# A change to a kernel

A Trainium2 kernel in Tile. Each change is traced through the code before it is run; then its result is given, and at the end why.

## The inputs

From the reference program:

~~~python
D_MODEL = 1024
BATCH = 1
SEQ = 256
DEPTH = 1
ATTN_HEADS = 6
ATTN_HEAD_DIM = 64
ATTN_WIDTH = ATTN_HEADS * ATTN_HEAD_DIM
MOBA_BLOCK = 256
MOBA_TOPK = 3
MOBA_QUERY_CHUNK = 64
SSD_HEADS = 6
SSD_HEAD_DIM = 64
SSD_WIDTH = SSD_HEADS * SSD_HEAD_DIM
SSD_GROUPS = 2
SSD_STATE = 128
SSD_CONV = 4
SSD_CHUNK = 128
XBC_WIDTH = SSD_WIDTH + 2 * SSD_GROUPS * SSD_STATE
POOL_WINDOWS = (2, 4, 8, 16)
POOL_GROUPS = len(POOL_WINDOWS)
POOL_GROUP_DIM = 64
POOL_WIDTH = POOL_GROUPS * POOL_GROUP_DIM
MIX_WIDTH = ATTN_WIDTH + SSD_WIDTH + POOL_WIDTH
IN_PROJ_WIDTH = 3 * ATTN_WIDTH + SSD_WIDTH + XBC_WIDTH + SSD_HEADS + POOL_WIDTH
FFN_HIDDEN = ((8 * D_MODEL // 3 + 255) // 256) * 256
NORM_EPS = 1e-6
NEG_INF = -1e30
CTX_LEN = 256
GRID_W = 64
N_HEADS = 8
HEAD_DIM = 64
D_ATTN = N_HEADS * 2 * HEAD_DIM
D_HYENA = D_MODEL
SHORT_CONV = 3
FILTER_EMB = 33
FILTER_ORDER = 64
DECAY_TARGET = 1e-2
FAST_DECAY_PCT = 0.3
SLOW_DECAY_PCT = 1.5
D_FF = 2816
ROPE_THETA = 10000.0
def setup_inputs(seed=0):
    out = dict(first_inputs(seed))
    for name, value in second_inputs(seed + 1).items():
        if name != "x":
            out[name + "_2"] = value
    return out
def setup_inputs(seed=0):
    import zlib
    import numpy as np
    out = dict(_drawn_inputs(seed))
    spreads = {}
    factors = {'conv_b': 3.688,
     'b_ada_2': 3.528,
     'norm_g_2': 4.758,
     'hy_conv_b_2': 8.0,
     'filt_b1_2': 6.502,
     'filt_b2_2': 5.885,
     'filt_b3_2': 4.794,
     'filt_freq_2': 8.0,
     'lambda_k1_2': 8.0,
     'subln_g_2': 8.0}
    for name, (base, spread) in spreads.items():
        noise = np.random.default_rng([zlib.crc32(name.encode()), seed]).standard_normal(out[name].shape)
        drawn = base * np.exp(spread * noise) if base else spread * noise
        out[name] = jnp.asarray(drawn.astype(out[name].dtype))
    for name, factor in factors.items():
        out[name] = (out[name] * factor).astype(out[name].dtype)
    return out
~~~

## The kernel

This version passes the check below. Parts that the changes do not touch are left out, as marked.

~~~python
import math
from contextlib import ExitStack
import numpy as np
import concourse.bass as bass
import concourse.tile as tile
import concourse.bacc as bacc
from concourse import mybir
from concourse.bass_utils import run_bass_kernel_spmd
F32 = mybir.dt.float32
F32R = mybir.dt.float32r
I32 = mybir.dt.int32
AF = mybir.ActivationFunctionType
OP = mybir.AluOpType
AX = mybir.AxisListType
T = 256
DM = 1024
HID1 = 2816
HID2 = 2816
EPS = 1e-6
NEG = -1e30
LAM_INIT = 0.8 - 0.6 * math.exp(-0.3 * 0)
CHUNK = 256
WIN_BLOCKS = ([("xbc", i) for i in range(7)] + [("z", i) for i in range(3)] + [("p", i) for i in range(2)]
              + [("q", i) for i in range(3)] + [("k", i) for i in range(3)])
WIN_START = {"q": 0, "k": 384, "v": 768, "z": 1152, "xbc": 1536, "dt": 2432, "p": 2438}
def groups_of(npairs, per):
    out = []
    i = 0
    while i < npairs:
        n = min(per, npairs - i)
        out.append((i, n))
        i += n
    return out
class Cols:
    def __init__(self):
        self.n = 0
        self.at = {}
    def add(self, name, n):
        self.at[name] = (self.n, n)
        self.n += n
PARAMS = Cols()
for _name, _n in (("norm_ffn", 8), ("norm_g", 48), ("b_ada", 72),
                  ("conv_w", 28), ("conv_b", 7), ("ssd_norm", 3), ("pool_scale", 2), ("d_skip", 3),
                  ("hy_w", 72), ("hy_b", 24), ("hy_bias", 8), ("fb1", 1), ("fb2", 1), ("fb3", 1),
                  ("ffreq", 1), ("dt_bias", 6), ("a_log", 6), ("subln", 128)):
    PARAMS.add(_name, _n)
def cols(v):
    v = np.asarray(v, dtype=np.float32).reshape(-1, 128)
    return v.T
def rows(v):
    v = np.asarray(v).reshape(1, -1)
    return np.broadcast_to(v, (128, v.shape[1]))
def pad128(v):
    out = np.zeros((128, 1), np.float32)
    out[:v.shape[0], 0] = v
    return out
def kblocks(w):
    k, n = w.shape
    return w.reshape(k // 128, 128, n).transpose(1, 0, 2)
def chunked(w, width=CHUNK):
    k, n = w.shape
    return np.ascontiguousarray(
        w.reshape(k // 128, 128, n // width, width).transpose(2, 1, 0, 3))
def wide(w):
    k, n = w.shape
    return np.ascontiguousarray(
        w.reshape(2, k // 256, 128, n // 512, 512).transpose(3, 0, 2, 1, 4))
def down_groups(w, groups):
    return np.concatenate([wide(w[p0 * 256:(p0 + n) * 256]).reshape(-1) for p0, n in groups])
CAT_ORDER = (4, 5, 6, 7, 3, 0, 1, 2)
# ... lines 71 to 130 left out
def prep(i):
# ... lines 132 to 137 left out
    p = {
        "norm_ffn": cols(g["norm_ffn"]),
        "norm_g": cols(g["norm_g_2"]), "b_ada": cols(g["b_ada_2"]),
        "conv_w": cols(g["conv_w"]), "conv_b": cols(g["conv_b"]), "ssd_norm": cols(g["ssd_norm"]),
        "pool_scale": cols(g["pool_scale"]), "d_skip": cols(np.repeat(g["d_skip"].reshape(-1), 64)),
        "hy_w": cols(g["hy_conv_w_2"]), "hy_b": cols(g["hy_conv_b_2"]), "hy_bias": cols(g["hy_bias_2"]),
        "fb1": pad128(g["filt_b1_2"][0]), "fb2": pad128(g["filt_b2_2"][0]), "fb3": pad128(np.tile(g["filt_b3_2"][0], 2)),
        "ffreq": pad128(np.tile(g["filt_freq_2"][0], 2)), "dt_bias": rows(g["dt_bias"]), "a_log": rows(g["a_log"]),
# ... lines 146 to 155 left out
    a["w_v1"] = np.ascontiguousarray(kblocks(np.concatenate([w_in[:, 1024:1152], w_in[:, 2432:2438]], axis=1)))
    pw = np.zeros((128, 2, 128), np.float32)
    for q in range(4):
        o = 64 * (q % 2)
        pw[o:o + 64, q // 2, o:o + 64] = g["pool_w"][0, q]
    a["pool_w"] = pw
    a["w_out"] = wide(g["w_out"][0].reshape(8, 128, DM)[list(CAT_ORDER)].reshape(DM, DM))
    a["w_gu"] = chunked(g["w_gate_up"][0])
# ... lines 164 to 178 left out
def body(ctx, tc, A, out, dbg=None):
    nc = tc.nc
    V, S, P, PE = nc.vector, nc.scalar, nc.gpsimd, nc.tensor
    dbg = dbg or {}
    cst = ctx.enter_context(tc.tile_pool(name="cst", bufs=1))
    wp = ctx.enter_context(tc.tile_pool(name="wp", bufs=1))
    big = ctx.enter_context(tc.tile_pool(name="big", bufs=1))
    tmp = ctx.enter_context(tc.tile_pool(name="tmp", bufs=1))
    psp = ctx.enter_context(tc.tile_pool(name="psp", bufs=1, space=bass.MemoryType.PSUM))
    NB8 = 13
    def view(t, shape):
        n = 1
        for d_ in shape[1:]:
            n *= d_
        v = t[0:shape[0], 0:n]
        if len(shape) == 3:
            v = v.rearrange("p (a b) -> p a b", a=shape[1])
        elif len(shape) == 4:
            v = v.rearrange("p (a b c) -> p a b c", a=shape[1], b=shape[2])
        elif len(shape) == 5:
            v = v.rearrange("p (a b c d) -> p a b c d", a=shape[1], b=shape[2], c=shape[3])
        return v
    def new(pool, cap, shape, dt, name, tag, bufs):
        return view(pool.tile([128, cap], dt, name=name, tag=tag, bufs=bufs), shape)
    def s8(name, shape, dt=F32):
        return new(big, 2048, shape, dt, name, "s8", NB8)
    def t2(name, shape, dt=F32):
        return new(tmp, 512, shape, dt, name, "t2", 6)
    def t1(name, shape, dt=F32):
        return new(tmp, 256, shape, dt, name, "t1", 6)
    def stat_acc(name):
        return new(tmp, 256, [128, T], F32, name, "stat", 1)
    def tiny(name, shape):
        return new(tmp, 16, shape, F32, name, "tiny", 16)
    def mm_ps(name, shape):
        return new(psp, 512, shape, F32, name, "mm", 4)
    def sm_ps(name, shape):
        return new(psp, 512, shape, F32, name, "sm", 4)
    def show(name, ap):
        if name in dbg:
            nc.sync.dma_start(dbg[name], ap)
    def f(ap):
        return ap.bitcast(F32)
    x = s8("x", [128, 2, DM])
    ident = cst.tile([128, 128], F32, name="ident")
    prm = cst.tile([128, PARAMS.n], F32, name="prm")
    gmix = cst.tile([128, 8], F32, name="gmix")
    for tb in range(2):
        for c in range(2):
            nc.sync.dma_start(x[:, tb, c * 512:c * 512 + 512], A["x"][tb, :, c * 512:c * 512 + 512])
        if tb == 0:
            nc.sync.dma_start(ident, A["ident"])
            nc.sync.dma_start(gmix, A["gmix"])
    def pc(name, j=0, n=1):
        o, _ = PARAMS.at[name]
        return prm[:, o + j:o + j + n]
    ones = cst.tile([128, 128], F32, name="ones")
    V.memset(ones, 1.0)
    def split(src, hi, lo, eng=None):
        S.copy(hi, src)
        (eng or V).tensor_tensor(lo, src, f(hi), op=OP.subtract)
    def chunk(src, kb, w, eng=None, parts=2):
        raw = new(wp, 2048, [128, kb, w], F32, "raw", "raw", 3)
# ... lines 242 to 257 left out
        def get(k, c0, c1):
            i, kk = (0, k) if k < h0 else (1, k - h0)
            return his[i][:, kk, c0:c1], los[i][:, kk, c0:c1]
        return get
    def flat(name, off, kb, w=CHUNK):
        src = A[name]
        return bass.AP(tensor=src.tensor, offset=src.offset + off, ap=[[kb * w, 128], [w, kb], [1, w]])
    def mm3(ps, wpair, xpair, first, last):
        wh, wl = wpair
        xh, xl = xpair
        PE.matmul(ps, wh, xh, start=first, stop=False)
        PE.matmul(ps, wh, xl, start=False, stop=False)
        return PE.matmul(ps, wl, xh, start=False, stop=last)
    def fm_block(ps, get, c0, hh, hl, ks):
        for n, k in enumerate(ks):
            mm = mm3(ps, get(k, c0, c0 + 128), (hh(k), hl(k)), n == 0, n == len(ks) - 1)
        return mm
    def fm_pair(items, hh, hl, ks):
        for n, k in enumerate(ks):
            for ps, get, c0 in items:
                mm3(ps, get(k, c0, c0 + 128), (hh(k), hl(k)), n == 0, n == len(ks) - 1)
    def tm_block(ps, get, w, hh, hl, tb, ks):
        t0 = tb * 128
        for n, k in enumerate(ks):
            wh, wl = get(k, 0, w)
            xh, xl = hh(k)[:, t0:t0 + 128], hl(k)[:, t0:t0 + 128]
            PE.matmul(ps, xh, wh, start=n == 0, stop=False)
            PE.matmul(ps, xh, wl, start=False, stop=False)
            PE.matmul(ps, xl, wh, start=False, stop=n == len(ks) - 1)
    def wide_part(ps, get, hh, hl, tb, k0, n, first, last):
        t0 = tb * 128
        for i in range(n):
            wh, wl = get(i, 0, 512)
            xh, xl = hh(k0 + i)[:, t0:t0 + 128], hl(k0 + i)[:, t0:t0 + 128]
            PE.matmul(ps, xh, wh, start=first and i == 0, stop=False)
            PE.matmul(ps, xh, wl, start=False, stop=False)
            PE.matmul(ps, xl, wh, start=False, stop=last and i == n - 1)
    def kb_of(t):
        return lambda k: t[:, k, :]
    def rsqrt(y, m, n):
        mh = tiny("mh", [128, n])
        q = tiny("nq", [128, n])
        V.tensor_scalar(y.bitcast(I32), m.bitcast(I32), -0.5, 1597463007.0, op0=OP.mult, op1=OP.add)
        V.tensor_scalar(mh, m, -0.5, None, op0=OP.mult)
        for _ in range(3):
            V.tensor_tensor(q, y, y, op=OP.mult)
            V.tensor_tensor(q, q, mh, op=OP.mult)
            V.scalar_tensor_tensor(y, q, 1.5, y, op0=OP.add, op1=OP.mult)
    def sumsq(dst, src, eng=None):
        n = src.shape[-1]
        jk = new(tmp, 512, [128, n], F32, "jq", "t2", 6) if n <= 512 else wada("jq", [128, n])
        if eng is V:
            V.scalar_tensor_tensor(jk, src, 1.0, src, op0=OP.mult, op1=OP.mult, accum_out=dst)
        else:
            S.activation(jk, src, AF.Square, accum_out=dst)
    def rstd(parts, scale=None):
        k = parts.shape[1]
        m = tiny("m", [128, k])
# ... lines 316 to 318 left out
        col = [slice(j, j + 1) for j in range(k)]
        if scale is None:
            for j, c in enumerate(col):
                V.tensor_scalar(m[:, c], parts[:, j, 0:1], parts[:, j, 1:2], EPS * DM, op0=OP.add, op1=OP.add)
        else:
            for j, c in enumerate(col):
                V.tensor_scalar(m[:, c], parts[:, j, 0:1], parts[:, j, 1:2], scale[:, c], op0=OP.add, op1=OP.mult)
            for j, c in enumerate(col):
                V.tensor_scalar(m[:, c], m[:, c], scale[:, c], EPS * DM, op0=OP.mult, op1=OP.add)
        V.tensor_scalar(y.bitcast(I32), m.bitcast(I32), -0.5, 1597463007.0 + 5 * 2 ** 23, op0=OP.mult, op1=OP.add)
        V.tensor_scalar(mh, m, -0.5 / DM, None, op0=OP.mult)
# ... lines 330 to 335 left out
    def by_token(src, r, share=()):
        xn = s8("xn", [128, 2, DM])
        for tb in range(2):
            for c in range(2):
                cs = slice(c * 512, c * 512 + 512)
                if tb == 1 and c in share:
                    V.tensor_scalar(xn[:, tb, cs], src[:, tb, cs], r[tb], None, op0=OP.mult)
                else:
                    S.activation(xn[:, tb, cs], src[:, tb, cs], AF.Copy, scale=r[tb])
        return xn
    def halves(r):
        return [r[:, tb:tb + 1] for tb in range(2)]
    def turn(src, p, ps=None, tbs=(0, 1)):
        if ps is None:
            ps = sm_ps("tr", [128, 2, T])
        for i in range(2):
            b = 2 * p + i
            for tb in tbs:
                PE.transpose(ps[:, i, tb * 128:tb * 128 + 128], src[:, tb, b * 128:b * 128 + 128], ident)
        return ps
    def scaled(ps, p, gcol, shift, hi, lo):
        if shift is None:
            for i in range(2):
                S.activation(hi(2 * p + i), ps[:, i], AF.Copy, scale=gcol(2 * p + i))
                V.scalar_tensor_tensor(lo(2 * p + i), ps[:, i], gcol(2 * p + i), f(hi(2 * p + i)),
                                       op0=OP.mult, op1=OP.subtract)
            return
        t = t2("nt", [128, 2, T])
        for i in range(2):
            b = 2 * p + i
            S.activation(t[:, i], ps[:, i], AF.Identity, bias=shift(b), scale=gcol(b))
            V.tensor_copy(hi(b), t[:, i])
            V.tensor_tensor(lo(b), t[:, i], f(hi(b)), op=OP.subtract)
    def to_features(src, gcol, shift, hi, lo, apart=False):
        if apart:
            ps = [turn(src, p, None, (0,)) for p in range(4)]
        for p in range(4):
            scaled(turn(src, p, ps[p], (1,)) if apart else turn(src, p), p, gcol, shift, hi, lo)
    grows = nc.dram_tensor("grows", [4, DM], F32, kind="Internal").ap()
    def row_of(dst, col, i):
        nc.sync.dma_start(bass.AP(tensor=grows.tensor, offset=grows.offset + i * DM, ap=[[1, 128], [128, 8]]), col)
        nc.sync.dma_start(dst, bass.AP(tensor=grows.tensor, offset=grows.offset + i * DM, ap=[[0, 128], [1, DM]]))
    def bcast_tok(r):
        ps = sm_ps("rb", [128, T])
        for j in range(2):
            b = t1("rbc", [128, 128])
            V.tensor_copy(b, r[:, j:j + 1].to_broadcast([128, 128]))
            PE.matmul(ps[:, j * 128:j * 128 + 128], b, ident, start=True, stop=True)
        return ps
    def pair_new(nm):
        return s8(nm + "h", [128, 8, T], F32R), s8(nm + "l", [128, 8, T], F32R)
    def wada(name, shape):
        return new(tmp, DM, shape, F32, name, "wada", 3)
    hh, hl = pair_new("hx")
    K8 = list(range(8))
    HH, HL = kb_of(hh), kb_of(hl)
# ... lines 392 to 403 left out
    mod = cst.tile([128, 72], F32, name="mod")
    modc = cst.tile([128, 40], F32, name="modc")
    def ada(j0, j1):
        for c in range(j0, j1):
            w = wada("wada", [128, DM])
            nc.sync.dma_start(w, A["w_ada"][c])
            if c < 40:
                jk = wada("jk", [128, DM])
                V.scalar_tensor_tensor(jk, w, 1.0, cc[:, 1], op0=OP.mult, op1=OP.mult, accum_out=modc[:, c:c + 1])
            V.scalar_tensor_tensor(w, w, 1.0, cc[:, 0], op0=OP.mult, op1=OP.mult, accum_out=mod[:, c:c + 1])
    kscr = nc.dram_tensor("kscr", [128, 4, DM], F32, kind="Internal").ap()
    fs = cst.tile([128, 8], F32, name="fsum")
    def hyena_filter():
# ... lines 417 to 427 left out
        MAGIC = 12582912.0
        for l in range(3):
            M_ = 128 if l == 2 else 64
            wl_ = fw[0:kk, 2:4].rearrange("p a b -> p (a b)") if l == 2 else fw[0:kk, l]
            ps = sm_ps("fm", [M_, T])
            PE.matmul(ps, wl_, cur[0:kk], start=True, stop=True)
            y = t1("fy", [M_, T])
            V.tensor_scalar(y, ps, pc(("fb1", "fb2", "fb3")[l])[0:M_], pc("ffreq")[0:M_], op0=OP.add, op1=OP.mult)
            n = t1("fn", [M_, T])
            V.tensor_scalar(n, y, 1.0 / (2 * math.pi), MAGIC, op0=OP.mult, op1=OP.add)
            V.tensor_scalar(n, n, MAGIC, None, op0=OP.subtract)
            for cst_ in (C1, C2, C3):
                V.scalar_tensor_tensor(y, n, -cst_, y, op0=OP.mult, op1=OP.add)
# ... lines 441 to 455 left out
        for hf in range(2):
# ... lines 457 to 459 left out
            for tb in range(2):
                dec = t2("dec", [128, 512])
                nc.sync.dma_start(dec, A["decay"][:, tb, cs])
                for i in range(2):
                    ps = sm_ps("pf", [128, 512])
                    PE.matmul(ps, (cur, cud)[i][:, tb * 128:tb * 128 + 128], fw4[:, cs], start=True, stop=True)
                    V.tensor_tensor(fsd[:, i, tb], ps, dec, op=OP.mult)
# ... lines 467 to 471 left out
                yield
            psn = sm_ps("psn", [128, 4])
            for c in range(4):
                for tb in range(2):
# ... lines 476 to 482 left out
        for hf, fsd in enumerate(fsds):
            cs = slice(hf * 512, hf * 512 + 512)
            for i in range(2):
                parts = []
                for par in (i, 1 - i):
                    ps = sm_ps("ks", [128, 512])
                    PE.matmul(ps, tf[:, 2 * par + i], fsd[:, i, par], start=True, stop=True)
                    kt = t2("kt", [128, 512])
# ... lines 491 to 493 left out
                P.tensor_tensor(ks, parts[0], parts[1], op=OP.add)
                P.tensor_tensor(parts[0], parts[0], parts[1], op=OP.subtract)
                for m, k_ in enumerate((ks, parts[0])):
                    nc.sync.dma_start(kscr[:, 2 * i + m, cs], k_)
# ... lines 498 to 509 left out
    def evac_win(ps, items):
        for j, (nm, i) in enumerate(items):
            src = ps[j]
            if nm == "xbc":
                u_ = t1("xu", [128, T])
                V.tensor_tensor(u_, src, rb0, op=OP.mult)
                src = u_
                t = t1("cv", [128, T])
                S.activation(t, src, AF.Identity, bias=pc("conv_b", i), scale=pc("conv_w", 3 * 7 + i))
                for k in range(3):
                    d = 3 - k
                    V.scalar_tensor_tensor(t[:, d:], src[:, :T - d], pc("conv_w", k * 7 + i), t[:, d:],
                                           op0=OP.mult, op1=OP.add)
                S.activation(xc[:, i], t, AF.Silu)
            elif nm == "q":
                V.scalar_tensor_tensor(qk1[:, i], src, 0.125, rb0, op0=OP.mult, op1=OP.mult)
            elif nm == "k":
                V.tensor_tensor(qk1[:, 3 + i], src, rb0, op=OP.mult)
            elif nm == "p":
                V.tensor_tensor(pl[:, i, 16:], src, rb0, op=OP.mult)
            else:
                V.tensor_tensor(z1[:, i], src, rb0, op=OP.mult)
                S.activation(z1[:, i], z1[:, i], AF.Silu)
    win_mm = {}
    def win_chunk(c):
        get = chunk(A["w_in"][c], 8, 256, (None, P if c in (1,2,3,4,5,6,7,8,) else None)) if c else get0
        if c == 0:
            ps = [mm_ps("win", [128, T]) for _ in range(2)]
            fm_pair([(ps[ob], get, ob * 128) for ob in range(2)], HH, HL, K8)
        else:
            ps = mm_ps("win", [128, 2, T])
            ps = [ps[:, ob] for ob in range(2)]
            for ob in range(2):
                mm = fm_block(ps[ob], get, ob * 128, HH, HL, K8)
            win_mm[c] = mm.ins
        evac_win(ps, WIN_BLOCKS[2 * c:2 * c + 2])
    def v_chunk(nm, w):
        getv = chunk(A[nm], 8, w, (None, P))
        ps = mm_ps("p" + nm, [128, 2, w])
        for tb in range(2):
            tm_block(ps[:, tb], getv, w, HH, HL, tb, K8)
        return ps
    def bc6(ap):
        return ap[:, None, :].to_broadcast([128, 2, 6])
    win_chunk(0)
    tri = cst.tile([128, 128], F32, name="tri")
    smask = cst.tile([128, 128], F32, name="smask")
    amask = cst.tile([128, 256], F32, name="amask")
    rope = cst.tile([128, 2, T], F32, name="rope")
    win_chunk(1)
    next(filt)
    win_chunk(2)
    ps = v_chunk("w_v1", 134)
    nc.sync.dma_start(tri, A["tri"])
    nc.sync.dma_start(smask, A["smask"])
    for tb in range(2):
        S.activation(v1[:, tb, 256:384], ps[:, tb, 0:128], AF.Copy, scale=r0[:, tb:tb + 1])
        V.scalar_tensor_tensor(dtr[:, tb], ps[:, tb, 128:134], r0[:, tb:tb + 1], pc("dt_bias", 0, 6),
                               op0=OP.mult, op1=OP.add)
    win_chunk(3)
    win_chunk(4)
    ab = tiny("ab", [128, 2, 6])
    V.scalar_tensor_tensor(ab, dtr, -1.0, dtr, op0=OP.mult, op1=OP.min)
    S.activation(ab, ab, AF.Exp)
    al = tiny("al", [128, 6])
    S.activation(al, pc("a_log", 0, 6), AF.Exp)
    den = tiny("den", [128, 2, 6])
    V.tensor_scalar(den, ab, 2.0, None, op0=OP.add)
    V.reciprocal(den, den)
    V.tensor_tensor(ab, ab, den, op=OP.mult)
    s2_ = tiny("s2", [128, 2, 6])
    V.tensor_tensor(s2_, ab, ab, op=OP.mult)
    pol = tiny("pol", [128, 2, 6])
    V.tensor_scalar(pol, s2_, 2.0 / 17, None, op0=OP.mult)
    for kk in (15, 13, 11, 9, 7, 5, 3):
        V.scalar_tensor_tensor(pol, pol, 2.0 / kk, s2_, op0=OP.add, op1=OP.mult)
    V.scalar_tensor_tensor(pol, pol, 2.0, ab, op0=OP.add, op1=OP.mult)
    dt = tiny("dt", [128, 2, 6])
    V.scalar_tensor_tensor(dt, dtr, 0.0, pol, op0=OP.max, op1=OP.add)
    dta = tiny("dta", [128, 2, 6])
    V.scalar_tensor_tensor(dta, dt, -1.0, bc6(al), op0=OP.mult, op1=OP.mult)
    ps = sm_ps("acu", [128, 2, 6])
    for c in range(2):
        with tc.issue_after(win_mm[4]):
            PE.matmul(ps[:, c], tri, dta[:, c], start=True, stop=True)
    acum = tiny("acum", [128, 2, 6])
    V.tensor_copy(acum, ps)
    ps = sm_ps("tot", [128, 6])
    PE.matmul(ps, ones, dta[:, 0], start=True, stop=True)
    dend = tiny("dend", [128, 6])
    V.tensor_tensor(dend, ps, acum[:, 0], op=OP.subtract)
    S.activation(dend, dend, AF.Exp)
    ssb = s8("ssb", [128, 2048])
    xdt = [ssb[:, 384 * i:384 * i + 384].rearrange("p (a b) -> p a b", a=6) for i in range(2)]
    xdd = ssb[:, 768:1152].rearrange("p (a b) -> p a b", a=6)
    prev = ssb[:, 1152:1536].rearrange("p (a b) -> p a b", a=6)
    GT = ssb[:, 1536:2048].rearrange("p (a b) -> p a b", a=4)
    for c in range(2):
        ps = sm_ps("xT", [128, 6, 64])
        for b in range(3):
            PE.transpose(ps[:, 2 * b:2 * b + 2].rearrange("p a c -> p (a c)"), xc[:, b, c * 128:c * 128 + 128], ident)
        V.tensor_tensor(xdt[c], ps, dt[:, c, :, None].to_broadcast([128, 6, 64]), op=OP.mult)
    V.tensor_tensor(xdd, xdt[0], dend[:, :, None].to_broadcast([128, 6, 64]), op=OP.mult)
    ps = sm_ps("bT", [128, 2, 128])
    for g in range(2):
        PE.transpose(ps[:, g], xc[:, 3 + g, 0:128], ident)
    bT = t1("bT", [128, 2, 128])
    S.copy(bT, ps)
    ps = sm_ps("stt", [128, 6, 64])
    for g in range(2):
        PE.matmul(ps[:, 3 * g:3 * g + 3].rearrange("p a c -> p (a c)"), bT[:, g],
                  xdd[:, 3 * g:3 * g + 3].rearrange("p a c -> p (a c)"), start=True, stop=True)
    S.copy(prev, ps)
    ps = sm_ps("G", [128, 4, 128])
    for g in range(2):
        for c in range(2):
            PE.matmul(ps[:, 2 * g + c], xc[:, 3 + g, c * 128:c * 128 + 128], xc[:, 5 + g, c * 128:c * 128 + 128],
                      start=True, stop=True)
    S.copy(GT, ps)
    def ssd_decay(h):
        g = h // 3
        psa = sm_ps("psa", [128, 2, 128])
        for c in range(2):
            db = t1("db", [128, 128])
            V.tensor_copy(db, dta[:, c, h:h + 1].to_broadcast([128, 128]))
            PE.matmul(psa[:, c], db, tri, start=True, stop=True)
        M = t2("M", [128, 3, 128])
        S.activation(M[:, 2], psa[:, 1], AF.Exp)
        for c in range(2):
            V.scalar_tensor_tensor(M[:, c], psa[:, c], acum[:, c, h:h + 1], smask, op0=OP.subtract, op1=OP.add)
        S.activation(M[:, 0:2], M[:, 0:2], AF.Exp)
        V.tensor_tensor(M[:, 2], M[:, 2], xc[:, 5 + g, 128:256], op=OP.mult)
        V.tensor_tensor(M[:, 0:2], M[:, 0:2], GT[:, 2 * g:2 * g + 2], op=OP.mult)
        return M
    Ms = {0: ssd_decay(0)}
    for b in range(3):
        psy = sm_ps("psy", [128, T])
        for hh_ in range(2):
            h = 2 * b + hh_
            o = 64 * hh_
            if h < 5:
                Ms[h + 1] = ssd_decay(h + 1)
            M = Ms.pop(h)
            PE.matmul(psy[o:o + 64, 0:128], xdt[0][:, h], M[:, 0], start=True, stop=True)
            PE.matmul(psy[o:o + 64, 128:256], xdt[1][:, h], M[:, 1], start=True, stop=False)
            PE.matmul(psy[o:o + 64, 128:256], prev[:, h], M[:, 2], start=False, stop=True)
        V.scalar_tensor_tensor(xc[:, b], xc[:, b], pc("d_skip", b), psy, op0=OP.mult, op1=OP.add)
    next(filt)
    win_chunk(5)
    next(filt)
    csrc = A["cc"]
    nc.sync.dma_start(cc, bass.AP(tensor=csrc.tensor, offset=csrc.offset, ap=[[0, 128], [DM, 2], [1, DM]]))
    S.activation(cc, cc, AF.Silu)
    nc.sync.dma_start(amask, A["amask"])
    nc.sync.dma_start(rope, A["rope"])
    ch, cl = pair_new("cat")
    gsel = cst.tile([128, 3, 2], F32, name="gsel")
    V.memset(gsel, 0.0)
    V.memset(gsel[:, 0, 0:1], 1.0)
    V.memset(gsel[0:64, 1, 0:1], 1.0)
    V.memset(gsel[64:128, 1, 1:2], 1.0)
    V.memset(gsel[:, 2, 1:2], 1.0)
    ys = z1
    sq = wada("ysq", [128, 3, T])
    for b in range(3):
        V.tensor_tensor(ys[:, b], xc[:, b], z1[:, b], op=OP.mult)
        S.activation(sq[:, b], ys[:, b], AF.Square)
    ps = sm_ps("gst", [128, 2, 2])
    for tb in range(2):
        for b in range(3):
            PE.matmul(ps[:, tb], sq[:, b, tb * 128:tb * 128 + 128], gsel[:, b], start=b == 0, stop=b == 2)
    m = tiny("m", [128, 2, 2])
    V.tensor_scalar(m, ps, 1.0 / 192, EPS, op0=OP.mult, op1=OP.add)
    r = tiny("r", [128, 2, 2])
    rsqrt(r.rearrange("p a b -> p (a b)"), m.rearrange("p a b -> p (a b)"), 4)
    rbs = []
    for tb in range(2):
        RB = t2("RB", [128, 2, 192])
        V.tensor_copy(RB, r[:, tb, :, None].to_broadcast([128, 2, 192]))
        rbs.append(RB.rearrange("p a b -> p (a b)"))
    for b in range(3):
        ps = sm_ps("rbg", [128, T])
        for tb in range(2):
            PE.matmul(ps[:, tb * 128:tb * 128 + 128], rbs[tb][:, b * 128:b * 128 + 128], ident, start=True, stop=True)
        t = t1("nt", [128, T])
        V.scalar_tensor_tensor(t, ys[:, b], pc("ssd_norm", b), ps, op0=OP.mult, op1=OP.mult)
        split(t, ch[:, 3 + b], cl[:, 3 + b])
    pinv = t2("pinv", [128, 2, T])
    nc.sync.dma_start(pinv, A["pinv"])
    pw = cst.tile([128, 2, 128], F32, name="pw")
    nc.sync.dma_start(pw, A["pool_w"])
    A0, A1 = plm[:, 1], plm[:, 2]
    D = slice(16, 16 + T)
    def sh(n):
        return slice(16 - n, 16 + T - n)
    P.tensor_tensor(A0[:, :, D], pl[:, :, D], pl[:, :, sh(1)], op=OP.add)
    P.tensor_tensor(A1[64:128, 0, D], A0[64:128, 0, D], A0[64:128, 0, sh(2)], op=OP.add)
    P.tensor_tensor(A1[:, 1, D], A0[:, 1, D], A0[:, 1, sh(2)], op=OP.add)
    P.tensor_copy(A1[0:64, 0, D], A0[0:64, 0, D])
    P.tensor_tensor(A0[:, 1, D], A1[:, 1, D], A1[:, 1, sh(4)], op=OP.add)
    P.tensor_tensor(A1[64:128, 1, D], A0[64:128, 1, D], A0[64:128, 1, sh(8)], op=OP.add)
    P.tensor_copy(A1[0:64, 1, D], A0[0:64, 1, D])
    P.tensor_tensor(A1[:, :, D], A1[:, :, D], pinv, op=OP.mult)
    P.tensor_tensor(A1[:, :, D], A1[:, :, D], pl[:, :, D], op=OP.subtract)
    for b in range(2):
        ps = sm_ps("pp", [128, T])
        PE.matmul(ps, pw[:, b], A1[:, b, D], start=True, stop=True)
        S.activation(ch[:, 6 + b], ps, AF.Copy, scale=pc("pool_scale", b))
        V.scalar_tensor_tensor(cl[:, 6 + b], ps, pc("pool_scale", b), f(ch[:, 6 + b]), op0=OP.mult, op1=OP.subtract)
    for c in (6, 7, 8):
        win_chunk(c)
    ps = v_chunk("w_v0", 256)
    for tb in range(2):
        S.activation(v1[:, tb, 0:256], ps[:, tb], AF.Copy, scale=r0[:, tb:tb + 1])
    def att_soft(h):
        b, o = h // 2, 64 * (h % 2)
        sc = sm_ps("sc", [128, 3, 128])
        PE.matmul(sc[:, 0], qk1[o:o + 64, b, 0:128], qk1[o:o + 64, 3 + b, 0:128], start=True, stop=True)
        PE.matmul(sc[:, 1:3].rearrange("p a c -> p (a c)"), qk1[o:o + 64, b, 128:256], qk1[o:o + 64, 3 + b, :],
                  start=True, stop=True)
        sm = t2("sm", [128, 3, 128])
        nm = tiny("nm", [128, 2])
        ssum = tiny("ssum", [128, 2])
        for i, (c0, c1) in enumerate(((1, 3), (0, 1))):
            w = sm[:, c0:c1].rearrange("p a c -> p (a c)")
            V.tensor_tensor(w, sc[:, c0:c1].rearrange("p a c -> p (a c)"), amask[:, 128 * i:256], op=OP.add)
            V.tensor_reduce(nm[:, i:i + 1], w, axis=AX.X, op=OP.max, negate=True)
            S.activation(w, w, AF.Exp, bias=nm[:, i:i + 1], accum_out=ssum[:, i:i + 1])
        V.reciprocal(ssum, ssum)
        for i, (c0, c1) in enumerate(((1, 3), (0, 1))):
            w = sm[:, c0:c1].rearrange("p a c -> p (a c)")
            if i:
                V.tensor_scalar(w, w, ssum[:, i:i + 1], None, op0=OP.mult)
            else:
                S.mul(w, w, ssum[:, i:i + 1])
        return sm
    Ps = {0: att_soft(0)}
    for b in range(3):
        po = sm_ps("po", [128, T])
        for hh_ in range(2):
            h = 2 * b + hh_
            o = 64 * hh_
            if h < 5:
                Ps[h + 1] = att_soft(h + 1)
            next(filt, None)
            sm = Ps.pop(h)
            pt = sm_ps("pt", [128, 3, 128])
            for i in range(3):
                PE.transpose(pt[:, i], sm[:, i], ident)
            PT = t2("PT", [128, 3, 128])
            S.copy(PT, pt)
            PE.matmul(po[o:o + 64, :], v1[:, 0, h * 64:h * 64 + 64], PT[:, 0:2].rearrange("p a c -> p (a c)"),
                      start=True, stop=False)
            PE.matmul(po[o:o + 64, 128:256], v1[:, 1, h * 64:h * 64 + 64], PT[:, 2], start=False, stop=True)
        split(po, ch[:, b], cl[:, b])
    show("cat_h", f(ch))
    show("cat_l", f(cl))
    CH, CL = (lambda i: ch[:, CAT_ORDER[i]]), (lambda i: cl[:, CAT_ORDER[i]])
    sq1 = tiny("sq1", [128, 2, 2])
    hh, hl = pair_new("hf")
    HFH, HFL = kb_of(hh), kb_of(hl)
    wps = {(c, tb): mm_ps("wo", [128, 512]) for c in range(2) for tb in range(2)}
    for half in range(2):
        for c in range(2):
            get = chunk(A["w_out"][c, half], 4, 512, (V, P))
            for tb in range(2):
                wide_part(wps[c, tb], get, CH, CL, tb, 4 * half, 4, half == 0, half == 1)
                if half:
                    d = x[:, tb, c * 512:c * 512 + 512]
                    V.tensor_tensor(d, d, wps[c, tb], op=OP.add)
                    sumsq(sq1[:, tb, c:c + 1], d)
    show("x1", x)
    xn = by_token(x, halves(rstd(sq1)), (0, 1))
    for _ in range(5):
        next(filt, None)
    to_features(xn, lambda b: pc("norm_ffn", b), None, HFH, HFL)
    for _ in filt:
        pass
    show("fs", fs)
    def up_single(h_, wname, npairs, p, hid, q, eng):
        SH, SL = h_
        ga = chunk(A[wname][p], 8, 256, eng if p == 0 else None)
        ua = chunk(A[wname][npairs + p], 8, 256, eng if p == 0 else None)
        pg = mm_ps("pg", [128, 2, T])
        pu = mm_ps("pu", [128, 2, T])
        if p == 0:
            for ob in range(2):
                fm_pair([(pg[:, ob], ga, ob * 128), (pu[:, ob], ua, ob * 128)], SH, SL, K8)
        else:
            for ps, get in ((pg, ga), (pu, ua)):
                for ob in range(2):
                    fm_block(ps[:, ob], get, ob * 128, SH, SL, K8)
        a = new(tmp, 512, [128, 2, T], F32, "sg", "sg", 2)
        S.activation(a, pg, AF.Silu)
        ins = V.tensor_tensor(a, a, pu, op=OP.mult)
        split(a, hid[q // 2][:, q % 2, 0], hid[q // 2][:, q % 2, 1])
        return ins
    def up_joint(jh, jl, wname, npairs, p, hid, q):
        ga = chunk(A[wname][p], 8, 256)
        ua = chunk(A[wname][npairs + p], 8, 256)
        pg = [mm_ps("pg", [128, 512]) for _ in range(2)]
        pu = [mm_ps("pu", [128, 512]) for _ in range(2)]
        if p == 0:
            for s_ in (1, 0):
                cs = slice(s_ * T, s_ * T + T)
                SH, SL = (lambda k: jh(k)[:, cs]), (lambda k: jl(k)[:, cs])
                for ob in range(2):
                    fm_pair([(pg[ob][:, cs], ga, ob * 128), (pu[ob][:, cs], ua, ob * 128)], SH, SL, K8)
        else:
            for ps, get in ((pg, ga), (pu, ua)):
                for ob in range(2):
                    fm_block(ps[ob], get, ob * 128, jh, jl, K8)
        for ob in range(2):
            a = new(tmp, 512, [128, 512], F32, "sg", "sg", 2)
            S.activation(a, pg[ob], AF.Silu)
            ins = V.tensor_tensor(a, a, pu[ob], op=OP.mult)
            split(a, hid[q][:, 0, ob], hid[q][:, 1, ob])
        return ins
    def piece(wdn, off, n, c, half, eng=None):
        return chunk(flat(wdn, off + (2 * c + half) * n * 128 * 512, n, 512), n, 512, eng)
    def down(wdn, off, kb, streams, first, last, tail=False, eng=None, ahead={}):
        n = kb // 2
        def load(c, half, eng=None):
            return ahead.get((c, half)) or piece(wdn, off, n, c, half, eng)
        if tail:
            (h_, l_), sink = streams[0]
            ps = {(c, tb): mm_ps("pd", [128, 512]) for c in range(2) for tb in range(2)}
            for c in range(2):
                get = load(c, 0)
                for tb in range(2):
                    wide_part(ps[c, tb], get, h_, l_, tb, 0, n, True, False)
            gets = [load(c, 1) for c in range(2)]
            for tb in range(2):
                for c in range(2):
                    wide_part(ps[c, tb], gets[c], h_, l_, tb, n, n, False, True)
                    sink(ps[c, tb], c, tb, first, last)
            return
        for c in range(2):
            ps = {(i, tb): mm_ps("pd", [128, 512]) for i in range(len(streams)) for tb in range(2)}
            for half in range(2):
                get = load(c, half, eng if c == 1 else None)
                for i, ((h_, l_), sink) in enumerate(streams):
                    for tb in range(2):
                        wide_part(ps[i, tb], get, h_, l_, tb, half * n, n, half == 0, half == 1)
                        if half:
                            sink(ps[i, tb], c, tb, first, last)
    def ffn_single(h_, wup, wdn, npairs, groups, sink, each=None, hook=None, tail=False, eng=None):
        off = 0
        for gi, (p0, n) in enumerate(groups):
            hid = [s8("hid", [128, 2, 2, 2, T], F32R) for _ in range((n + 1) // 2)]
            for q in range(n):
                ins = up_single(h_, wup, npairs, p0 + q, hid, q, eng)
                if each:
                    with tc.issue_after(ins.ins):
                        each(p0 + q)
            acc = (lambda k: hid[k // 4][:, (k // 2) % 2, 0, k % 2], lambda k: hid[k // 4][:, (k // 2) % 2, 1, k % 2])
            last = gi == len(groups) - 1
            if last and hook:
                hook()
            down(wdn, off, 2 * n, [(acc, sink)], gi == 0, last, tail and last)
            off += 2 * n * 128 * DM
    ADA1 = (1, 1, 2, 1, 2, 1, 2, 1, 2, 1, 2)
    ADA2 = (5, 6, 6, 6, 6, 6, 6, 6, 6, 3, 0)
    acc_ = [0]
    def ada_next(n):
        j0, j1 = acc_[0], acc_[0] + n
        if n == 0:
            return
        ada(j0, j1)
        acc_[0] = j1
        V.tensor_tensor(mod[:, j0:j1], mod[:, j0:j1], pc("b_ada", j0, n), op=OP.add)
        if j0 < 40:
            j1 = min(j1, 40)
            V.tensor_tensor(modc[:, j0:j1], modc[:, j0:j1], pc("b_ada", j0, j1 - j0), op=OP.add)
    def a_col(nm, m_, sc_, g_):
        t = cst.tile([128, 8], F32, name=nm)
        V.scalar_tensor_tensor(t, m_[:, 8 * sc_:8 * sc_ + 8], 1.0, pc("norm_g", 8 * g_, 8), op0=OP.add, op1=OP.mult)
        return lambda b: t[:, b:b + 1]
    def sh_col(m_, k):
        return lambda b: m_[:, 8 * k + b:8 * k + b + 1]
    def g_col(nm, m_, k, g_, half):
        t = cst.tile([128, 8], F32, name=nm)
        V.scalar_tensor_tensor(t, m_[:, 8 * k:8 * k + 8], 0.5 if half else 1.0, pc("norm_g", 8 * g_, 8),
                               op0=OP.mult, op1=OP.mult)
        return t
    cx = s8("ctx", [128, 2, DM])
    for tb in range(2):
        nc.sync.dma_start(cx[:, tb], A["ctx"][tb])
    joint = []
    def jpart(i, s_):
        return lambda k: joint[2 * i + k // 4][:, k % 4, s_ * T:s_ * T + T]
    def ctx_norm():
        joint.extend(s8("j", [128, 4, 512], F32R) for _ in range(4))
        sq = tiny("sqc", [128, 2, 2])
        for tb in range(2):
            for c in range(2):
                sumsq(sq[:, tb, c:c + 1], cx[:, tb, c * 512:c * 512 + 512])
        to_features(by_token(cx, halves(rstd(sq))), a_col("Ac0", modc, 1, 0), sh_col(modc, 0), jpart(0, 1), jpart(1, 1))
    sq2, sq2g = tiny("sq2", [128, 2, 2]), tiny("sq2g", [128, 2, 2])
    fin = {}
    def sink1(ps, c, tb, first, last):
        cs = slice(c * 512, c * 512 + 512)
        d = x[:, tb, cs]
        V.tensor_tensor(d, d, ps, op=OP.add)
        if last:
            if not fin:
                fin["g"] = s8("gfin", [128, 2048])[:, 0:DM]
                src = A["gfin"]
                nc.sync.dma_start(fin["g"], bass.AP(tensor=src.tensor, offset=src.offset, ap=[[0, 128], [1, DM]]))
                fin["x"] = s8("xg", [128, 2, DM])
            g = fin["x"][:, tb, cs]
            V.tensor_tensor(g, d, fin["g"][:, cs], op=OP.mult)
            sumsq(sq2[:, tb, c:c + 1], d)
            sumsq(sq2g[:, tb, c:c + 1], g)
    ffn_single((HFH, HFL), "w_gu", "w_dn", HID1 // 256, GRP1, sink1,
               each=lambda p: ada_next(ADA1[p]), hook=ctx_norm)
    show("x2", x)
    xg = fin["x"]
    r1 = rstd(sq2)
    r12 = rstd(sq2g, r1)
    V.tensor_tensor(r12, r12, r1, op=OP.mult)
    to_features(by_token(xg, halves(r12), (0, 1)), a_col("Ax0", mod, 1, 0), sh_col(mod, 0), jpart(0, 0), jpart(1, 0))
    for tb in range(2):
        S.activation(x[:, tb], xg[:, tb], AF.Copy, scale=r1[:, tb:tb + 1])
    show("xs", x)
    def post_norm(acc, r, res, tb, to=None, sqn=None, eng=None):
        for c in range(2):
            cs = slice(c * 512, c * 512 + 512)
            d = res[:, tb, cs]
            V.scalar_tensor_tensor(d, acc[:, tb, cs], r, d, op0=OP.mult, op1=OP.add)
            if to is not None:
                nc.sync.dma_start(to[tb, :, cs], d)
            if sqn is not None:
                sumsq(sqn[:, tb, c:c + 1], d, eng)
    def next_input(acc, sq, res, acol, scol, h_, apart=False):
        sqn = tiny("sqn", [128, 2, 2])
        if apart:
            r = [rstd(sq[:, tb:tb + 1]) for tb in range(2)]
            rn = []
            for tb in range(2):
                post_norm(acc, r[tb], res, tb, None, sqn, (V, None)[tb])
                rn.append(rstd(sqn[:, tb:tb + 1]))
        else:
            r = halves(rstd(sq))
            for tb in range(2):
                post_norm(acc, r[tb], res, tb, None, sqn)
            rn = halves(rstd(sqn))
        to_features(by_token(res, rn, (0,) if apart else (0, 1)), acol, scol, kb_of(h_[0]), kb_of(h_[1]), apart)
    def into_mixer(nm, acc, sq, res, m_):
        h_ = pair_new("hm" + nm)
        next_input(acc, sq, res, a_col("A2" + nm, m_, 4, 2), sh_col(m_, 3), h_)
        return h_
# ... lines 962 to 964 left out
        def sink(ps, c, tb, first, last):
            cs = slice(c * 512, c * 512 + 512)
            d = acc[:, tb, cs]
            if first:
                S.copy(d, ps)
            else:
                V.tensor_tensor(d, d, ps, op=OP.add)
            if last:
                sumsq(sq[:, tb, c:c + 1], d)
                V.tensor_tensor(d, d, row()[:, cs], op=OP.mult)
# ... lines 975 to 1006 left out
    HH, HL, CHH, CHL = kb_of(hh), kb_of(hl), kb_of(hch), kb_of(hcl)
# ... lines 1008 to 1015 left out
    nlam = cst.tile([128, 1], F32, name="nlam")
    V.scalar_tensor_tensor(nlam, lam[:, 0:1], -1.0, lam[:, 1:2], op0=OP.mult, op1=OP.add)
    V.tensor_scalar(nlam, nlam, LAM_INIT, None, op0=OP.subtract)
    sg = cst.tile([128, 128], F32, name="sg8")
    V.tensor_scalar(sg, pc("subln", 0, 128), 1.0 - LAM_INIT, None, op0=OP.mult)
    def rotate(dst, ps, scale, eng):
        w = wada("rot", [128, 2, 2, T])
        src, sw = w[:, 0], w[:, 1]
        if scale is None:
            S.copy(src, ps)
        else:
            S.mul(src, ps, scale)
        V.stream_shuffle(sw, src, [(i + 16) % 32 for i in range(32)])
        eng.tensor_tensor(sw, sw, rope[:, None, 1, :].to_broadcast([128, 2, T]), op=OP.mult)
        eng.tensor_tensor(src, src, rope[:, None, 0, :].to_broadcast([128, 2, T]), op=OP.mult)
        eng.tensor_tensor(dst, src, sw, op=OP.add)
# ... lines 1032 to 1034 left out
        ps = mm_ps("pq", [128, 2, T])
# ... lines 1036 to 1038 left out
    LOW, HIGH = slice(0, 64), slice(64, 128)
    def proj_kv(c):
        kk = s8("kk", [128, 2, 2, 2 * T], F32R)
        get = chunk(A["w_in2"][16 + c], 8, 256)
        def stack(src, c0):
            d0, d1 = kk[:, 0, :, c0:c0 + T], kk[:, 1, :, c0:c0 + T]
            S.copy(d0[LOW], src[LOW])
            V.tensor_tensor(d0[HIGH], src[LOW], f(d0[LOW]), op=OP.subtract)
            S.copy(d1[HIGH], src[HIGH])
            V.tensor_tensor(d1[LOW], src[HIGH], f(d1[HIGH]), op=OP.subtract)
        ps = mm_ps("pk", [128, 2, T])
        for ob in range(2):
# ... lines 1051 to 1054 left out
        ps = mm_ps("pkc", [128, 2, T])
# ... lines 1056 to 1063 left out
        S.copy(qq[LOW, 1], src[HIGH])
        V.tensor_tensor(qq[LOW, 2], src[LOW], f(qq[LOW, 0]), op=OP.subtract)
        V.tensor_tensor(qq[HIGH, 2], src[HIGH], f(qq[HIGH, 1]), op=OP.subtract)
        vv = wada("vc", [128, 2, 2, 256])
        get = chunk(A["w_in2"][20 + c], 8, 256)
# ... lines 1069 to 1075 left out
    def diff_soft(kk, qq, hh_, qb):
# ... lines 1077 to 1080 left out
        for mp in range(2):
            r_ = (LOW, HIGH)[mp]
            sc = sm_ps("dsc", [128, 512])
            PE.matmul(sc, qq[:, mp, hh_, qs], kk[:, mp, hh_, :], start=True, stop=False)
            PE.matmul(sc, qq[r_, 2, hh_, qs], kk[r_, mp, hh_, :], start=False, stop=True)
# ... lines 1086 to 1095 left out
    def flush(n):
        while len(waiting) > n:
            waiting.pop(0)()
    def heads(c, kk, qq, vv):
# ... lines 1100 to 1103 left out
        def values(h, qb, PT):
            po = sm_ps("dpo", [128, 128])
            for i in range(4):
                PE.matmul(po, PT[:, i], vv[:, i // 2, i % 2, h * 128:h * 128 + 128], start=i == 0, stop=i == 3)
            S.copy(o[:, h, qb], po)
            jk = t1("jo", [128, 128])
            S.activation(jk, po, AF.Square, accum_out=ss[:, 2 * h + qb:2 * h + qb + 1])
        def finish():
            V.tensor_scalar(ss, ss, 1.0 / 128, EPS, op0=OP.mult, op1=OP.add)
            rr = tiny("rr", [128, 4])
            rsqrt(rr, ss, 4)
            ps = sm_ps("oT", [128, 2, T])
            for h, qb in todo:
                V.scalar_tensor_tensor(o[:, h, qb], o[:, h, qb], rr[:, 2 * h + qb:2 * h + qb + 1], sg,
                                       op0=OP.mult, op1=OP.mult)
                PE.transpose(ps[:, h, qb * 128:qb * 128 + 128], o[:, h, qb], ident)
            split(ps, oh[:, 2 * c:2 * c + 2], ol[:, 2 * c:2 * c + 2])
        for n, (h, qb) in enumerate(todo):
            if n + 1 < len(todo):
                soft[todo[n + 1]] = diff_soft(kk, qq, *todo[n + 1])
            p = soft.pop((h, qb))
            pt = sm_ps("dpt", [128, 4, 128])
            for i in range(4):
                PE.transpose(pt[:, i], p[:, i * 128:i * 128 + 128], ident)
            PT = new(tmp, 512, [128, 4, 128], F32, "dPT", "sg", 2)
# ... lines 1129 to 1140 left out
    def conv3(dst, src, blk):
        S.activation(dst, src, AF.Identity, bias=pc("hy_b", blk), scale=pc("hy_w", 24 + blk))
        V.scalar_tensor_tensor(dst[:, 1:], src[:, :T - 1], pc("hy_w", blk), dst[:, 1:], op0=OP.mult, op1=OP.add)
        V.scalar_tensor_tensor(dst[:, :T - 1], src[:, 1:], pc("hy_w", 48 + blk), dst[:, :T - 1],
                               op0=OP.mult, op1=OP.add)
    def hy_chunk(c):
        get = chunk(A["w_in2"][c], 8, 256)
        ps = mm_ps("pz", [128, 2, T])
        for ob in range(2):
            fm_block(ps[:, ob], get, ob * 128, HH, HL, K8)
        return ps
    for c in range(4):
        ps = hy_chunk(4 + c)
        for ob in range(2):
            conv3(u[:, 2 * c + ob], ps[:, ob], 8 + 2 * c + ob)
        ps = hy_chunk(8 + c)
# ... lines 1157 to 1167 left out
    def conv_time(qc):
        ps = sm_ps("uTp", [128, 2, 2, 128])
        for par in range(2):
            for c in range(2):
                PE.transpose(ps[:, par, c], u[:, 2 * qc + c, par::2], ident)
        uTs[qc] = t2("uT", [128, 2, 256])
        S.copy(uTs[qc].rearrange("p a (b c) -> p a b c", b=2), ps)
        for blk in (2 * qc, 2 * qc + 1):
            P.tensor_scalar(u[:, blk], u[:, blk], pc("hy_bias", blk), None, op0=OP.mult)
    def conv_freq(qc):
        uT = uTs.pop(qc)
        kq = wada("kq", [128, 4, 256])
        nc.sync.dma_start(kq, kscr[:, :, qc * 256:qc * 256 + 256])
        pa = sm_ps("pre", [128, 2, 256])
        pb = sm_ps("pim", [128, 2, 256])
        for i, par, dst in ((0, 0, pa[:, 0]), (1, 1, pa[:, 1]), (0, 1, pb[:, 0]), (1, 0, pb[:, 1])):
            PE.matmul(dst, tf[:, 2 * par + i], uT[:, par], start=True, stop=True)
        KA, KB = kq[:, 0:2], kq[:, 2:4]
# ... lines 1186 to 1188 left out
        w, sp = wsp[:, 0], wsp[:, 1]
        for m, op in enumerate((OP.add, OP.subtract)):
            V.tensor_tensor(w[:, :, m], ta, pb, op=op)
        tb_ = t2("tb", [128, 2, 256])
        tc_ = t2("tc", [128, 2, 256])
        V.tensor_tensor(ta, w[:, 0], KA, op=OP.mult)
        P.tensor_tensor(tb_, w[:, 1], KB, op=OP.mult)
        V.tensor_tensor(ta, ta, tb_, op=OP.subtract)
        P.tensor_tensor(tc_, w[:, 0], KB, op=OP.mult)
        V.tensor_tensor(tb_, w[:, 1], KA, op=OP.mult)
        V.tensor_tensor(tb_, tb_, tc_, op=OP.add)
        for i, y in enumerate((ta, tb_)):
            for m, op in ((i, OP.add), (1 - i, OP.subtract)):
                V.tensor_tensor(sp[:, m, i], y[:, 0], y[:, 1], op=op)
        sps[qc] = sp
    def conv_back(qc):
        sp = sps.pop(qc)
        for c in range(2):
            blk = 2 * qc + c
            ps = sm_ps("yfm", [128, 2, 128])
            for par in range(2):
                for i in range(2):
# ... lines 1211 to 1217 left out
    STAGES = {0: ((0, 0), ), 1: ((1, 0), ), 3: ((2, 0), (0, 1), ), 4: ((1, 1), ), 6: ((2, 1), (0, 2), ), 7: ((1, 2), ), 9: ((2, 2), (0, 3), ), 10: ((1, 3), ), 12: ((2, 3), )}
    done = [0]
    def between():
        for stage, qc in STAGES.get(done[0], ()):
            (conv_time, conv_freq, conv_back)[stage](qc)
        done[0] += 1
    for c in range(4):
        ps = hy_chunk(c)
# ... lines 1226 to 1232 left out
    def gate(nm, base):
        th = s8(nm, [128, 8, T])
        for c in range(4):
            get = chunk(A["w_in2"][base + c], 8, 256)
            ps = mm_ps("pgt", [128, 2, T])
            for ob in range(2):
                fm_block(ps[:, ob], get, ob * 128, HH, HL, K8)
            S.activation(th[:, 2 * c:2 * c + 2], ps, AF.Tanh, scale=0.5)
            between()
        return th
# ... lines 1243 to 1245 left out
        ps = mm_ps("pda", [128, 2, T])
# ... lines 1247 to 1249 left out
        V.scalar_tensor_tensor(d, d, 1.0, ps, op0=OP.add, op1=OP.mult)
# ... lines 1251 to 1259 left out
    for c in range(4):
        get = chunk(A["w_hy"][c], 8, 256)
        ps = mm_ps("phy", [128, 2, T])
# ... lines 1263 to 1265 left out
        V.scalar_tensor_tensor(d, d, 1.0, ps, op0=OP.add, op1=OP.mult)
        V.tensor_tensor(d, d, th[0][:, 2 * c:2 * c + 2], op=OP.add)
        S.mul(mh_[:, 2 * c:2 * c + 2], d, 0.5)
        V.scalar_tensor_tensor(ml_[:, 2 * c:2 * c + 2], d, 0.5, f(mh_[:, 2 * c:2 * c + 2]),
                               op0=OP.mult, op1=OP.subtract)
    MH, ML = kb_of(mh_), kb_of(ml_)
    yo = s8("yo", [128, 2, DM])
# ... lines 1273 to 1290 left out
def kernel(**inputs):
    arrays = prep(inputs)
    nc = bacc.Bacc("TRN2", target_bir_lowering=False, num_devices=1)
    A = {}
    feed = {}
    for k, v in arrays.items():
        nm = "in_" + k + "_dram"
        A[k] = nc.dram_tensor(nm, v.shape, F32, kind="ExternalInput").ap()
        feed[nm] = v
    out = nc.dram_tensor("out_0_dram", (2, 128, DM), F32, kind="ExternalOutput").ap()
# ... lines 1301 to 1305 left out
~~~

## The check

Each version is built for the chip and then run in the instruction-level simulator with its race detector on. The run must end, and the outputs must be finite and agree with the reference within bounds. A version can fail by a data race, a semaphore race, a deadlock, NaN or inf, wrong values, a read of memory that it has not written, or a refusal by the build. The simulator fills memory that was never written with NaN and refuses most reads of bytes that still belong to an earlier tile. Tile gives a tile its slot at its first write; tiles of one tag take their slots in the order in which the code first writes them, while other ready work may be reordered; a deadlock over slots is found when the kernel is built.

## Change 1, to the kernel above

~~~diff
--- before.py
+++ after.py
@@ -711,11 +711,6 @@
     P.tensor_copy(A1[0:64, 1, D], A0[0:64, 1, D])
     P.tensor_tensor(A1[:, :, D], A1[:, :, D], pinv, op=OP.mult)
     P.tensor_tensor(A1[:, :, D], A1[:, :, D], pl[:, :, D], op=OP.subtract)
-    for b in range(2):
-        ps = sm_ps("pp", [128, T])
-        PE.matmul(ps, pw[:, b], A1[:, b, D], start=True, stop=True)
-        S.activation(ch[:, 6 + b], ps, AF.Copy, scale=pc("pool_scale", b))
-        V.scalar_tensor_tensor(cl[:, 6 + b], ps, pc("pool_scale", b), f(ch[:, 6 + b]), op0=OP.mult, op1=OP.subtract)
     for c in (6, 7, 8):
         win_chunk(c)
     ps = v_chunk("w_v0", 256)
@@ -752,6 +747,12 @@
             if h < 5:
                 Ps[h + 1] = att_soft(h + 1)
             next(filt, None)
+            if h == 1:
+                for b_ in range(2):
+                    ps = sm_ps("pp", [128, T])
+                    PE.matmul(ps, pw[:, b_], A1[:, b_, D], start=True, stop=True)
+                    S.activation(ch[:, 6 + b_], ps, AF.Copy, scale=pc("pool_scale", b_))
+                    V.scalar_tensor_tensor(cl[:, 6 + b_], ps, pc("pool_scale", b_), f(ch[:, 6 + b_]), op0=OP.mult, op1=OP.subtract)
             sm = Ps.pop(h)
             pt = sm_ps("pt", [128, 3, 128])
             for i in range(3):
~~~

### Trace

1. The diff, in order.
 - Hunk 1 removes the two-trip pool projection that stood between the P chain on `A0`/`A1` and `win_chunk(6)`. It used tag "sm" (two "pp" tiles), read `pw` and `A1`, and wrote `ch[:, 6:8]` and `cl[:, 6:8]`.
 - Hunk 2 adds the same four statements, with loop name `b_`, inside the attention loop under `if h == 1`, after `next(filt, None)` and before `Ps.pop(h)`. Tags, shapes and indices are unchanged.

2. Does the guard fire exactly once? `h = 2 * b + hh_`: b=0 gives h=0, 1; b=1 gives 2, 3; b=2 gives 4, 5. Only b=0, hh_=1 meets it. There `b_` takes 0, 1, so blocks 6 and 7 are each written once. `b` stays 0, so the later `split(po, ch[:, b], cl[:, b])` writes block 0. The separate name closes this.

3. Is `ps` clobbered? Inside the loop the names used are `po`, `pt`, `sm`, `sc`. The last earlier `ps`, from `v_chunk("w_v0", 256)`, is consumed by the two `S.activation(v1[:, tb, 0:256], ...)` lines before the loop. After the loop `wps` is used, and the helpers bind their own `ps`. No stale use remains.

4. Does `A1` still hold the pooled values at h=1? `A1 = plm[:, 2]`, last written by `P.tensor_tensor(A1[:, :, D], ..., op=OP.subtract)`. Code between there and the new read: chunks 6, 7, 8, `v_chunk`, `att_soft(0)`, `att_soft(1)`, `att_soft(2)`, the rest of head 0's trip (`pt`, `PT` and its `po` matmuls) and two filter steps.
 `WIN_BLOCKS` has xbc at 0–6, z at 7–9, p at 10–11, q at 12–14, k at 15–17. Chunk 6 is q0, q1; chunk 7 is q2, k0; chunk 8 is k1, k2. The "p" branch, which writes `pl`, ran only in chunk 5. The printed writes go to `qk1` and `v1`. The creation of `plm` is left out, but its tile is released only after its last accessor, now this matmul, so the move extends its life.

5. Does that longer life starve tag "s8" (13 slots)? Printed or evident large tiles around h=1: `x`, `cc`, `hx` pair, `cat` pair, and whatever holds `qk1`, `v1`/`z1` and `plm`. That is about nine, plus the filter's `fsd` tiles, of which there are two by `for hf in range(2)`. `ssb` ended with the SSD heads, and `xc` ended at `ys`. The `hf` pair is first written inside the attention loop, the first of the two before the new readers. The filter's remaining tiles are left out (`hyena_filter`), so the exact total cannot be formed. On the printed tiles two or more slots stay spare.

6. Tag "sm", four banks, walked at h=0, 1, 2.
 - h=0: sc(1), any filter tile, pt(0), then the first write of `po`.
 - h=1: sc(2), any filter tile, pp(0), pp(1), pt(1), then more writes to `po`.
 - h=2: the next `po` replaces the old one after `split` reads it.
 `po` holds one slot from h=0; three rotate. Each pp is freed by its own `S.activation` and `V.scalar_tensor_tensor`, which need `A1`, `pw`, `prm` and `ch`, none of which waits on pt(1). Could a filter tile be held across a yield? The printed `pf` tiles are drained by `V.tensor_tensor(fsd...)` before the yield. No cycle shows.

7. Could the pp matmuls disturb the open `po` sums? Each "sm" tile is 512 fp32, one 2 KiB bank. The Trainium skill states that a `first_mm` matmul clears written-bits only in the bank it writes, on the quadrants it touches. `po` is in another bank, so its bits stand. pp is a single `start=True, stop=True` group of 256 columns.

8. Ordering of the new neighbours. ACT reads pp and writes `ch`; V reads the same pp bank and `f(ch[:, 6 + b_])`, so V follows ACT through a tracked dependency, which also keeps the two readers of one bank apart. GpSimd wrote `A1`; the matmul's read of it is a tracked dependency too. Operand kinds are unchanged: fp32 SBUF inputs, PSUM output, SBUF destinations.

9. Who reads `ch` blocks 6 and 7 first? `CH` uses `CAT_ORDER = (4, 5, 6, 7, 3, 0, 1, 2)`; half 0 takes 4, 5, 6, 7. That is the `w_out` loop, after the attention loop in code, so the h=1 writes precede those reads. `show` does nothing without `dbg`. Attention writes only blocks 0–2, SSD blocks 3–5. Nothing reads 6 or 7 unwritten.

10. Weighing. The riskiest new access is the late read of `A1`; that no printed code in between writes `A1` closes it. The residual doubt is slot pressure from the unseen filter tiles while `plm` lives longer. A pass is forecast, with a deadlock over slots the likeliest alternative.

Verdict before the run: it passes the check (chance of passing: 90 in 100).

### Result

The version passed the check.

## Why change 1 passed

A near version read memory that it had not written, or went out of bounds:

~~~text
RuntimeError: Attempt to read data for sbuf tensor cath_881 (id: 127) accessed memory that's uninitialized
~~~

From that version to this one:

~~~diff
--- before.py
+++ after.py
@@ -749,9 +749,9 @@
             next(filt, None)
             if h == 1:
-                for b in range(2):
+                for b_ in range(2):
                     ps = sm_ps("pp", [128, T])
-                    PE.matmul(ps, pw[:, b], A1[:, b, D], start=True, stop=True)
-                    S.activation(ch[:, 6 + b], ps, AF.Copy, scale=pc("pool_scale", b))
-                    V.scalar_tensor_tensor(cl[:, 6 + b], ps, pc("pool_scale", b), f(ch[:, 6 + b]), op0=OP.mult, op1=OP.subtract)
+                    PE.matmul(ps, pw[:, b_], A1[:, b_, D], start=True, stop=True)
+                    S.activation(ch[:, 6 + b_], ps, AF.Copy, scale=pc("pool_scale", b_))
+                    V.scalar_tensor_tensor(cl[:, 6 + b_], ps, pc("pool_scale", b_), f(ch[:, 6 + b_]), op0=OP.mult, op1=OP.subtract)
             sm = Ps.pop(h)
             pt = sm_ps("pt", [128, 3, 128])
~~~

The moved block sits inside `for b in range(3)`, and the outer name `b` is still needed after it: `split(po, ch[:, b], cl[:, b])` runs once both heads of the trip are done. Python's `for` rebinds its name in the enclosing scope, a rule that comes from the code's language. What keeps this version right is `for b_ in range(2)`, with `b_` in every index of the four moved statements.

The near version looped over `b`. Its block runs at h = 1, the last head of outer trip 0, so `b` was left at 1 and the split of that trip wrote block 1. Trip 1 then wrote block 1 again and trip 2 wrote block 2. Block 0 was never written. The message names `cath_881` as uninitialized; `pair_new("cat")` gives that stem to `ch`. The reader is likely the second half of the `w_out` products, since `CAT_ORDER` is `(4, 5, 6, 7, 3, 0, 1, 2)` and block 0 falls in that half.

The rest of the move holds. `A1` gets no printed write between its subtract and the late matmul. `ch` and `cl` blocks 6 and 7 are still written before `w_out` in code order.

On a chip. No chip run of this version is shown, and a pass in the simulator leaves that open.

The trace in hindsight. The forecast was right. Step 2 decided it: the guard fires once, `b` stays 0, and the split writes block 0.

Step 9 asks "Who reads `ch` blocks 6 and 7 first?" and answers with the `w_out` loop. The first reader is `f(ch[:, 6 + b_])` in the moved subtract, which step 8 had already ordered after the activation.

Step 10 calls the late read of `A1` the riskiest access. The near run shows that the loop name was the break point, which step 2 had closed.

Steps 5 and 6 rested partly on the left-out lines of `hyena_filter` and on where `plm` and `qk1` are made. The pass settles their doubt: the build found no deadlock over slots in "s8" or "sm".

To carry over. When a block with its own loop is moved inside another Python loop, check that its loop name is not one the outer body still uses afterwards, here `b` in `split(po, ch[:, b], cl[:, b])`.
